# A change to a kernel

A Trainium2 kernel in Tile. Each change is traced through the code before it is run; then its result is given, and at the end why.

## The inputs

From the reference program:

~~~python
D_MODEL = 2048
BATCH = 1
SEQ = 256
DEPTH = 2
N_A_LAYERS = DEPTH // 2
N_B_LAYERS = DEPTH - N_A_LAYERS
CHUNK = 128
A_EXPAND = 2
A_WIDTH = A_EXPAND * D_MODEL
A_GROUPS = 8
A_GROUP_DIM = A_WIDTH // A_GROUPS
B_HEADS = 16
B_HEAD_DIM = D_MODEL // B_HEADS
B_WIDTH = B_HEADS * B_HEAD_DIM
Q_BLOCK = 128
DN_ALPHA = (2.0 * DEPTH) ** 0.25
DN_BETA = (8.0 * DEPTH) ** -0.25
LN_EPS = 1e-5
kernel_name = "yoco_gmlp_stickbreaking_deepnorm"
_drawn_inputs = setup_inputs
def setup_inputs(seed: int = 0) -> dict:
    key = jax.random.key(seed)
    ks = jax.random.split(key, 16)
    f32 = jnp.float32
    x = jax.random.normal(ks[0], (BATCH, SEQ, D_MODEL), f32)
    a_w_in = jax.random.normal(ks[1], (N_A_LAYERS, D_MODEL, 3 * A_WIDTH), f32) * D_MODEL ** -0.5
    a_b_in = 0.02 * jax.random.normal(ks[2], (N_A_LAYERS, 3 * A_WIDTH), f32)
    a_vln_g = 1.0 + 0.02 * jax.random.normal(ks[3], (N_A_LAYERS, A_WIDTH), f32)
    a_vln_b = 0.02 * jax.random.normal(ks[4], (N_A_LAYERS, A_WIDTH), f32)
    a_w_s = jax.random.normal(ks[5], (N_A_LAYERS, A_GROUPS, CHUNK, CHUNK), f32) * CHUNK ** -0.5
    a_b_s = 1.0 + 0.02 * jax.random.normal(ks[6], (N_A_LAYERS, A_GROUPS, CHUNK), f32)
    a_w_out = jax.random.normal(ks[7], (N_A_LAYERS, A_WIDTH, D_MODEL), f32) * (A_WIDTH ** -0.5 * DN_BETA)
    kv_w = jax.random.normal(ks[8], (D_MODEL, 2 * B_WIDTH), f32) * D_MODEL ** -0.5
    b_w_in = jax.random.normal(ks[9], (N_B_LAYERS, D_MODEL, 2 * B_WIDTH), f32) * D_MODEL ** -0.5
    b_w_out = jax.random.normal(ks[10], (N_B_LAYERS, B_WIDTH, D_MODEL), f32) * (B_WIDTH ** -0.5 * DN_BETA)
    ln_g = 1.0 + 0.02 * jax.random.normal(ks[11], (DEPTH, D_MODEL), f32)
    ln_b = 0.02 * jax.random.normal(ks[12], (DEPTH, D_MODEL), f32)
    return {"x": x, "a_w_in": a_w_in, "a_b_in": a_b_in, "a_vln_g": a_vln_g, "a_vln_b": a_vln_b,
            "a_w_s": a_w_s, "a_b_s": a_b_s, "a_w_out": a_w_out, "kv_w": kv_w,
            "b_w_in": b_w_in, "b_w_out": b_w_out, "ln_g": ln_g, "ln_b": ln_b}
def setup_inputs(seed=0):
    import zlib
    import numpy as np
    out = dict(_drawn_inputs(seed))
    spreads = {}
    factors = {'a_b_in': 8.0, 'a_vln_g': 8.0, 'a_vln_b': 8.0, 'a_b_s': 8.0}
    for name, (base, spread) in spreads.items():
        noise = np.random.default_rng([zlib.crc32(name.encode()), seed]).standard_normal(out[name].shape)
        drawn = base * np.exp(spread * noise) if base else spread * noise
        out[name] = __import__('jax').numpy.asarray(drawn.astype(out[name].dtype))
    for name, factor in factors.items():
        out[name] = (out[name] * factor).astype(out[name].dtype)
    return out
~~~

## The kernel

This version passes the check below.

~~~python
from contextlib import ExitStack
from itertools import zip_longest
import concourse.bass as bass
import concourse.tile as tile
from concourse import mybir
from concourse.masks import make_identity
from concourse._compat import with_exitstack
F32 = mybir.dt.float32
F32R = mybir.dt.float32r
AF = mybir.ActivationFunctionType
ALU = mybir.AluOpType
PSUM = bass.MemoryType.PSUM
P = 128
D = 2048
S = 256
NTOK = S // P
AW = 4096
G = 8
NT = 512
KD = D // P
KA = AW // P
HEADS = 16
HPT = NT // P
ALPHA = 4.0 ** 0.25
EPS = 1e-5
SCALE = float(P) ** -0.5
CK = 2
WB = 5
HPINS = {6: (0, 1)}
TAIL = 7
HEAD = 7
ACT_M = (1, 3)
PINS = {4: (0, 1), 5: (2, 3)}
WARM = 5
NP = 2
def plan(nk, hooks={}):
    each = (nk - 2 * NP) // CK
    steps = ["P1", "Q5", "P2", 1, "P6", 1, "U3", "P7", 1, 1, "Q3"] + [1] * (each - 4) + [0, "Q4"] + [0] * (each - 1)
    return [x for i, s in enumerate(steps) for x in [s, *hooks.get(i, ())]]
@with_exitstack
def trunk_kernel(ctx, tc, x, xT, w_in, b_in, vln_g, vln_b, w_sT, b_sT, w_out, kv_w, bw_in, bw_out, ln_g, ln_b, ln_gT, ln_bT, out):
    nc = tc.nc
    const = ctx.enter_context(tc.tile_pool(name="const", bufs=1))
    lead = ctx.enter_context(tc.tile_pool(name="lead", bufs=1))
    wraw = ctx.enter_context(tc.tile_pool(name="wraw", bufs=6))
    wspl = ctx.enter_context(tc.tile_pool(name="wspl", bufs=WB))
    big = ctx.enter_context(tc.tile_pool(name="big", bufs=25))
    bcp = ctx.enter_context(tc.tile_pool(name="bcp", bufs=3))
    small = ctx.enter_context(tc.tile_pool(name="small", bufs=2))
    ps_acc = ctx.enter_context(tc.tile_pool(name="ps_acc", bufs=4, space=PSUM))
    ps_aux = ctx.enter_context(tc.tile_pool(name="ps_aux", bufs=4, space=PSUM))
    uid = [0]
    def nm(s):
        uid[0] += 1
        return f"{s}_{uid[0]}"
    def big_tile(shape, dt, s):
        return big.tile(shape, dt, tag="big", name=nm(s))
    def aux(s):
        return ps_aux.tile([P, NT], F32, tag="aux", name=nm(s))
    def acc_bank(s):
        return ps_acc.tile([P, NT], F32, tag="acc", name=nm(s))
    last_w = []
    def bcast(row, q=nc.gpsimd, after=None):
        t = bcp.tile([P, NT], F32, tag="bc", name=nm("bc"))
        d = q.dma_start(t, row.partition_broadcast(P))
        if after:
            order(after, d)
        return t
    def split(hi, lo, src):
        h = nc.scalar.copy(hi, src)
        return h, nc.vector.tensor_tensor(out=lo, in0=src, in1=hi.bitcast(F32), op=ALU.subtract)
    def order(*ins):
        for a, b in zip(ins, ins[1:]):
            tc.add_manual_dep(b.ins, a.ins.name,
                              mybir.DependencyInfo(mybir.DependencyClass.NoSync, mybir.DependencyReason.DATA),
                              reason="issue order")
    def mm3(acc, ah, al, bh, bl, start, stop, **kw):
        first = nc.tensor.matmul(acc, lhsT=ah, rhs=bh, start=start, stop=False, **kw)
        nc.tensor.matmul(acc, lhsT=ah, rhs=bl, start=False, stop=False, **kw)
        nc.tensor.matmul(acc, lhsT=al, rhs=bh, start=False, stop=stop, **kw)
        return first
    lead.tile([P, P // 8], F32, name="pad")
    xTh = lead.tile([P, KD, S], F32R, name="xTh")
    xTl = lead.tile([P, KD, S], F32R, name="xTl")
    ident = lead.tile([P, P], F32, name="ident")
    ntri = lead.tile([P, P], F32R, name="ntri")
    nones = lead.tile([P, P], F32R, name="nones")
    make_identity(nc, ident)
    zrow = big_tile([P, 512], F32, "zrow")
    nc.vector.memset(zrow, 0.0)
    eps_t = const.tile([P, 1], F32, name="eps_t")
    nc.vector.memset(eps_t, EPS)
    lut = small.tile([P, 1], F32, tag="lut", name="lut", bufs=1)
    nc.scalar.activation(lut, eps_t, AF.Gelu_apprx_tanh)
    wz = big_tile([P, 512], F32R, "wz")
    nc.vector.tensor_copy(wz, zrow)
    warm = aux("warm")
    for i in range(WARM):
        nc.tensor.matmul(warm[:, 0:512], lhsT=wz[:, 0:P], rhs=wz, start=(i == 0), stop=(i == WARM - 1))
    def load_chunk(wv, c, col0, spill=False, ahead=None):
        r = wraw.tile([P, CK, NT], F32, tag="raw", name=nm("raw"))
        src = wv[:, c * CK : (c + 1) * CK, col0 : col0 + NT]
        if not ahead:
            last_w[:] = [nc.sync.dma_start(r, src)]
        if spill:
            wh, wl = big_tile([P, CK, NT], F32R, "wh"), big_tile([P, CK, NT], F32R, "wl")
        else:
            wh = wspl.tile([P, CK, NT], F32R, tag="wh", name=nm("wh"))
            wl = wspl.tile([P, CK, NT], F32R, tag="wl", name=nm("wl"))
        if ahead:
            steps = []
            for j in range(CK):
                x_split = ahead(j - CK)
                nc.sync.dma_start(r[:, j, :], src[:, j, :])
                steps += [split(wh[:, j, :], wl[:, j, :], r[:, j, :]), x_split]
            for engine in zip(*steps):
                order(*engine)
        else:
            split(wh, wl, r)
        return wh, wl
    def gemm(w, col0, nk, stat, evac, tail=0, head=0, ahead=None, halves=False, cuts=1, after=None):
        w_ = NT // cuts
        accs = [ps_acc.tile([P, w_ if tok else NT], F32, tag="acc", name=nm("acc")) for tok in range(NTOK)]
        wv = w.rearrange("(k p) n -> p k n", p=P)
        nch = nk // CK
        wh, wl = [None] * nch, [None] * nch
        def load(c):
            halve = halves and c == 0
            if ahead and not halve:
                ahead(c)
            wh[c], wl[c] = load_chunk(wv, c, col0, spill=nch - tail <= c < nch - WB or c < head - WB, ahead=ahead if halve else None)
        full = [(slice(0, NT), accs[0])], [(slice(0, w_), accs[1])]
        for i in range(1, cuts):
            full[1].append((slice(i * w_, (i + 1) * w_), ps_aux.tile([P, w_], F32, tag="aux", name=nm("acc"))))
        def use(c, toks, pieces=full):
            first = None
            for j in range(CK):
                k = c * CK + j
                sh, sl = stat(k)
                for tok in toks:
                    ts = slice(tok * P, (tok + 1) * P)
                    for cs, acc in pieces[tok]:
                        m = mm3(acc, sh[:, ts], sl[:, ts], wh[c][:, j, cs], wl[c][:, j, cs],
                                start=(k == 0), stop=(k == nk - 1))
                        first = first or m
            return first
        both = list(range(NTOK))
        for c in range(head):
            if c < head - WB:
                load(c)
            else:
                with tc.issue_after(after[0][0] if c < 6 else after[1][0]):
                    load(c)
            first = use(c, [0])
            for m in HPINS.get(c, ()):
                order(after[1][1][m], first)
        for c in range(head):
            use(c, [1])
        for c in range(head, nch - tail):
            load(c)
            use(c, both)
        for c in range(nch - tail, nch):
            load(c)
            use(c, [0])
        if tail:
            pins = evac(0, accs[0]) or {}
            for cs, acc in full[1]:
                for c in range(nch - tail, nch):
                    first = use(c, [1], (None, [(cs, acc)]))
                    for t in pins.get(c - (nch - tail), ()):
                        order(t, first)
                evac(1, acc, cs)
        else:
            for tok in both:
                evac(tok, accs[tok])
    kw = dict(skip_group_check=True)
    def a_forms(h, l, p):
        raw = big_tile([P, 2 * p, S], F32, "ar")
        nc.vector.tensor_tensor(out=raw, in0=h.bitcast(F32), in1=l.bitcast(F32), op=ALU.add)
        a11, a21, a12, a22 = [raw[:, k * p : (k + 1) * p, t * P : (t + 1) * P] for k in range(2) for t in range(2)]
        f = big_tile([P, 4, p, P], F32, "af")
        fh, fl = big_tile([P, 4, p, P], F32R, "afh"), big_tile([P, 4, p, P], F32R, "afl")
        for i, (a, b, op) in enumerate([(a21, a22, ALU.subtract), (f[:, 0], a11, ALU.subtract),
                                        (a11, a21, ALU.subtract), (a12, f[:, 1], ALU.add)]):
            nc.vector.tensor_tensor(out=f[:, i], in0=a, in1=b, op=op)
        split(fh, fl, f)
        return fh, fl
    def block(w, cols, nk, stat, forms, p, plan, snap, final):
        wv = w.rearrange("(k p) n -> p k n", p=P)
        b = [None] * 4
        def bank(i):
            if b[i] is None:
                b[i] = (aux if i in (1, 2) else acc_bank)("acc")
                return b[i], True
            return b[i], False
        def load(k, half):
            r = wraw.tile([P, CK, NT], F32, tag="raw", name=nm("raw"))
            nc.sync.dma_start(r[:, 0:p, :], wv[:, k : k + p, cols[half] : cols[half] + NT])
            return r[:, 0:p, :]
        def add(dst, src):
            nc.vector.tensor_tensor(out=dst, in0=dst, in1=src, op=ALU.add)
        raw = {}
        def product(i, src, a):
            wh = wspl.tile([P, CK, NT], F32R, tag="wh", name=nm("wh"))
            wl = wspl.tile([P, CK, NT], F32R, tag="wl", name=nm("wl"))
            split(wh[:, 0:p, :], wl[:, 0:p, :], src)
            acc, new = bank(i)
            for j in range(p):
                ah, al = a(j)
                mm3(acc, ah, al, wh[:, j, :], wl[:, j, :], new and j == 0, j == p - 1, **kw)
            return acc
        def quarter(k0, tok):
            def a(j):
                return tuple(t[:, tok * P : (tok + 1) * P] for t in stat(k0 + j))
            return a
        def form(i):
            return lambda j: (forms[0][:, i, j, :], forms[1][:, i, j, :])
        def P1():
            raw["x"], raw["y"], raw["z"] = load(0, 0), load(0, 1), load(p, 1)
            snap("P1", product(1, raw["x"], quarter(0, 0)))
            add(raw["x"], raw["y"])
        def Q5():
            snap("Q5", product(2, raw["x"], form(0)))
            add(raw["x"], raw["z"])
        def U3():
            add(raw["y"], raw["z"])
        def P2():
            raw["w"] = load(p, 0)
            product(0, raw["w"], quarter(p, 0))
        def P6():
            snap("P6", product(1, raw["x"], form(1)))
            add(raw["x"], raw["w"])
        def P7():
            snap("P7", product(1, raw["y"], form(2)))
        def Q3():
            product(2, raw["z"], form(3))
        def Q4():
            product(1, raw["x"], quarter(p, 1))
        steps = dict(P1=P1, Q5=Q5, P2=P2, P6=P6, U3=U3, P7=P7, Q3=Q3, Q4=Q4)
        left = {h: [2 * p + c * CK for c in range((nk - 2 * p) // CK)] for h in (0, 1)}
        def use(half, k0, wh, wl, toks):
            first = None
            for j in range(CK):
                k = k0 + j
                sh, sl = stat(k)
                for tok in toks:
                    ts = slice(tok * P, (tok + 1) * P)
                    acc, new = bank(2 * half + tok)
                    m = mm3(acc, sh[:, ts], sl[:, ts], wh[:, j, :], wl[:, j, :], new, k == nk - 1, **kw)
                    first = first or m
            return first
        for s in plan:
            if callable(s) or isinstance(s, str):
                steps.get(s, s)()
                continue
            k = left[s].pop(0)
            wh, wl = load_chunk(wv, k // CK, cols[s])
            use(s, k, wh, wl, (1, 0) if s else (0, 1))
            if not left[s]:
                for tok in range(NTOK):
                    final(tok, s, b[2 * s + tok])
    snapped = []
    def bias_block(w, cols, nk, stat, forms, p, plan, dst, then):
        def snap(name, acc):
            d = dst(*dict(P1=(0, 0), Q5=(1, 1), P6=(0, 1), P7=(1, 1))[name])
            snapped[:] = [nc.vector.tensor_tensor(out=d, in0=d, in1=acc, op=ALU.add if name in ("P1", "Q5") else ALU.subtract)]
        def final(tok, half, acc):
            d = dst(tok, half)
            nc.vector.tensor_tensor(out=d, in0=d, in1=acc, op=ALU.add)
            then(tok, half)
        block(w, cols, nk, stat, forms, p, plan, snap, final)
    def rsqrt_var(mv, s, fill=None):
        ve = small.tile([P, 1], F32, tag="ve", name=nm("ve"))
        nc.vector.tensor_scalar(out=ve, in0=mv[:, 1:2], scalar1=EPS, scalar2=None, op0=ALU.add)
        sd = small.tile([P, 1], F32, tag="sd", name=nm("sd"))
        nc.scalar.activation(sd, ve, AF.Sqrt)
        y0 = small.tile([P, 1], F32, tag="y0", name=nm("y0"))
        fillers = fill() if fill else []
        chain = [nc.vector.reciprocal(y0, sd)]
        t = small.tile([P, 1], F32, tag="nt", name=nm("nt"))
        chain.append(nc.vector.tensor_scalar(out=t, in0=y0, scalar1=y0, scalar2=ve, op0=ALU.mult, op1=ALU.mult))
        t2 = small.tile([P, 1], F32, tag="nt2", name=nm("nt2"))
        chain.append(nc.vector.tensor_scalar(out=t2, in0=t, scalar1=-0.5, scalar2=1.5, op0=ALU.mult, op1=ALU.add))
        y1 = small.tile([P, 1], F32, tag="y1", name=nm(s))
        chain.append(nc.vector.tensor_tensor(out=y1, in0=y0, in1=t2, op=ALU.mult))
        order(*[i for pair in zip_longest(fillers, chain) for i in pair if i is not None])
        return y1, chain[-1]
    def aggregate(stats, s, fill=None):
        mv = small.tile([P, 2], F32, tag="mv", name=nm("mv"))
        nc.vector.bn_aggr(mv, stats)
        return mv, *rsqrt_var(mv, s, fill and (lambda: fill(mv)))
    def ln_apply(dst, src, mv, rstd, g, b):
        nc.vector.scalar_tensor_tensor(out=dst, in0=src, scalar=mv[:, 0:1], in1=g, op0=ALU.subtract, op1=ALU.mult)
        nc.vector.scalar_tensor_tensor(out=dst, in0=dst, scalar=rstd, in1=b, op0=ALU.mult, op1=ALU.add)
    xTv = xT.rearrange("(k p) t -> p k t", p=P)
    def load_xT(a, b, q):
        xr = big_tile([P, b - a, S], F32, "xTr")
        q.dma_start(xr, xTv[:, a:b, :])
        for i in range(a, b, 2):
            e = min(i + 2, b)
            done = split(xTh[:, i:e, :], xTl[:, i:e, :], xr[:, i - a : e - a, :])
        return done
    def xstat(k):
        return xTh[:, k, :], xTl[:, k, :]
    def x_ahead(c):
        if c < 0:
            return load_xT(c + CK, c + CK + 1, nc.scalar)
        else:
            load_xT(c * CK, (c + 1) * CK, nc.sync)
    def bias_tile(s, c, q):
        t = big_tile([P, NTOK, NT], F32, s)
        for tok in range(NTOK):
            q.dma_start(t[:, tok, :], b_in[c : c + NT].partition_broadcast(P))
        return t
    vt = []
    vstats = big_tile([P, NTOK, G, 6], F32, "vstats")
    for n in range(2):
        v = big_tile([P, NTOK, NT], F32, "v")
        vt.append(v)
        bias = []
        def ahead(c, n=n, bias=bias):
            if n == 0 and c < 0:
                return x_ahead(c)
            if n == 0:
                x_ahead(c)
            if c == 5:
                bias.append(bcast(b_in[AW + n * NT : AW + (n + 1) * NT], nc.sync, after=last_w[0]))
        def evac_v(tok, acc, v=v, bias=bias, n=n):
            nc.vector.tensor_tensor(out=v[:, tok, :], in0=acc, in1=bias[0], op=ALU.add)
            nc.scalar.activation(v[:, tok, :], v[:, tok, :], AF.Gelu_apprx_tanh)
            nc.vector.bn_stats(vstats[:, tok, n, :], v[:, tok, :])
        gemm(w_in, AW + n * NT, KD, xstat, evac_v, ahead=ahead, halves=n == 0)
        if n == 0:
            xforms = a_forms(xTh[:, 0 : 2 * NP, :], xTl[:, 0 : 2 * NP, :], NP)
    for n in range(2, G, 2):
        pair = [bias_tile("v", AW + (n + i) * NT, nc.sync) for i in range(2)]
        vt += pair
        def v_then(tok, half, pair=pair, n=n):
            d = pair[1 - half][:, tok, :]
            nc.scalar.activation(d, d, AF.Gelu_apprx_tanh)
            nc.vector.bn_stats(vstats[:, tok, n + 1 - half, :], d)
        bias_block(w_in, (AW + (n + 1) * NT, AW + n * NT), KD, xstat, xforms, NP, plan(KD),
                   lambda tok, half, pair=pair: pair[1 - half][:, tok, :], v_then)
    wsh = big_tile([P, G, P], F32R, "wsh")
    wsl = big_tile([P, G, P], F32R, "wsl")
    wsr = big_tile([P, G, P], F32, "wsr")
    nc.sync.dma_start(wsr, w_sT.rearrange("g s t -> s g t"))
    nc.gpsimd.affine_select(out=wsr, in_=wsr, pattern=[[0, G], [1, P]], base=0, channel_multiplier=-1,
                            compare_op=ALU.is_ge, fill=0.0)
    split(wsh, wsl, wsr)
    bs = const.tile([P, G], F32, name="bs")
    nc.sync.dma_start(bs, b_sT)
    vmv, vrs = [], []
    def v_stats():
        for tok in range(NTOK):
            m, r, _ = aggregate(vstats[:, tok, :, :], f"vrs{tok}")
            m2 = const.tile([P, 2], F32, name=f"vmv{tok}")
            r2 = const.tile([P, 1], F32, name=f"vrstd{tok}")
            nc.vector.tensor_copy(m2, m)
            nc.vector.tensor_copy(r2, r)
            vmv.append(m2)
            vrs.append(r2)
    zTh, zTl = [], []
    vsp = {}
    def v_norm(n):
        gam = bcast(vln_g[n * NT : (n + 1) * NT])
        bet = bcast(vln_b[n * NT : (n + 1) * NT])
        v = vt[n]
        vsp[n] = vh, vl = big_tile([P, NTOK, NT], F32R, "vh"), big_tile([P, NTOK, NT], F32R, "vl")
        with tc.issue_after(snapped[0].ins):
            for tok in range(NTOK):
                ln_apply(v[:, tok, :], v[:, tok, :], vmv[tok], vrs[tok], gam, bet)
                split(vh[:, tok, :], vl[:, tok, :], v[:, tok, :])
    def z_transpose(gt):
        zh = big_tile([P, HPT, S], F32R, "zh")
        zl = big_tile([P, HPT, S], F32R, "zl")
        zTh.append(zh)
        zTl.append(zl)
        for half in range(2):
            tp = aux("ztp")
            for kk in range(2):
                for tok in range(NTOK):
                    c = (2 * half + kk) * P
                    nc.tensor.transpose(out=tp[:, (kk * NTOK + tok) * P : (kk * NTOK + tok + 1) * P],
                                        in_=gt[:, tok, c : c + P], identity=ident)
            hs = slice(2 * half, 2 * half + 2)
            split(zh[:, hs, :], zl[:, hs, :], tp.rearrange("p (k t) -> p k t", k=2))
    zforms = []
    def z_forms():
        zforms.extend(a_forms(zTh[0], zTl[0], NP))
    after_block = []
    for n in range(G):
        cols = (2 * AW + n * NT, n * NT)
        gt, u = [bias_tile(t, c, nc.gpsimd) for t, c in zip("gu", cols)]
        def ug_then(tok, half, gt=gt, u=u, n=n):
            if half:
                vh, vl = vsp[n]
                nc.scalar.activation(u[:, tok, :], u[:, tok, :], AF.Gelu_apprx_tanh)
                mp = aux("mix")
                mm3(mp, wsh[:, n, :], wsl[:, n, :], vh[:, tok, :], vl[:, tok, :], True, True)
                nc.vector.scalar_tensor_tensor(out=u[:, tok, :], in0=mp, scalar=bs[:, n : n + 1], in1=u[:, tok, :],
                                               op0=ALU.add, op1=ALU.mult)
            else:
                nc.scalar.activation(gt[:, tok, :], gt[:, tok, :], AF.Silu)
                nc.vector.tensor_tensor(out=gt[:, tok, :], in0=gt[:, tok, :], in1=u[:, tok, :], op=ALU.mult)
        hooks = {3: after_block, 9: [v_stats] * (n == 0) + [lambda n=n: v_norm(n)], 16: [z_forms] * (n == G - 1)}
        bias_block(w_in, cols, KD, xstat, xforms, NP, plan(KD, hooks),
                   lambda tok, half, gt=gt, u=u: (gt, u)[half][:, tok, :], ug_then)
        after_block = [lambda gt=gt: z_transpose(gt)]
    def residual_gemm(w, nk, stat, forms, rt, layer, finish, fill=None, cuts=1, hooks={}):
        groups = 3 + cuts
        stats = [small.tile([P, groups, 6], F32, tag=f"st{tok}{cuts}", name=nm("st"), bufs=1) for tok in range(NTOK)]
        gb, evacs = [], []
        def load_gb():
            for m in range(4):
                cs = slice(m * NT, (m + 1) * NT)
                lt = big_tile([P, 2, NT], F32, "lgb")
                g, b = lt[:, 0, :], lt[:, 1, :]
                nc.gpsimd.dma_start(g, ln_g[layer, cs].partition_broadcast(P))
                nc.gpsimd.dma_start(b, ln_b[layer, cs].partition_broadcast(P))
                gb.append((g, b))
        def snap(name, acc, n):
            tok, half = dict(P1=(0, 0), Q5=(1, 1), P6=(0, 1), P7=(1, 1))[name]
            r = rt[n + 1 - half][:, tok, :]
            if name == "P7":
                nc.vector.tensor_tensor(out=r, in0=r, in1=acc, op=ALU.subtract)
            else:
                nc.vector.scalar_tensor_tensor(out=r, in0=r, scalar=ALPHA, in1=acc, op0=ALU.mult,
                                               op1=ALU.subtract if name == "P6" else ALU.add)
        for n in range(4):
            last = n == 3
            paired = n < 2
            def evac(tok, acc, cs=slice(0, NT), n=n, last=last, paired=paired):
                r = rt[n][:, tok, cs]
                with tc.high_priority():
                    if paired and (tok, n % 2) != (1, 1):
                        nc.vector.tensor_tensor(out=r, in0=r, in1=acc, op=ALU.add)
                    else:
                        nc.vector.scalar_tensor_tensor(out=r, in0=r, scalar=ALPHA, in1=acc, op0=ALU.mult, op1=ALU.add)
                    if last and cuts > 1 and tok == 0:
                        for i in range(cuts):
                            nc.vector.bn_stats(stats[tok][:, n + i, :], rt[n][:, tok, i * NT // cuts : (i + 1) * NT // cuts])
                    else:
                        nc.vector.bn_stats(stats[tok][:, n + cs.start * cuts // NT, :], r)
                    if last and cs.stop == NT:
                        mv, rstd, ins = aggregate(stats[tok], "lrs", fill and (lambda mv: fill(tok, mv, gb)))
                        return finish(tok, mv, rstd, gb, ins)
            if not paired:
                if last:
                    load_gb()
                gemm(w, n * NT, nk, stat, evac, tail=TAIL if last else 0, cuts=cuts if last else 1)
            elif n % 2:
                ends = evacs.pop(), evac
                block(w, (n * NT, (n - 1) * NT), nk, stat, forms, NP, plan(nk, hooks),
                      lambda name, acc, n=n: snap(name, acc, n - 1),
                      lambda tok, half, acc, ends=ends: ends[1 - half](tok, acc))
            else:
                evacs.append(evac)
        return gb
    xv = x.rearrange("(c p) n -> p c n", p=P)
    rt = []
    for n in range(4):
        r = big_tile([P, NTOK, NT], F32, "r")
        nc.gpsimd.dma_start(r, xv[:, :, n * NT : (n + 1) * NT])
        rt.append(r)
    gT = const.tile([P, KD], F32, name="gT")
    bT = const.tile([P, KD], F32, name="bT")
    nc.gpsimd.dma_start(gT, ln_gT)
    nc.gpsimd.dma_start(bT, ln_bT)
    anchor = []
    def center(tok, mv, gb, m):
        r = rt[m][:, tok, :]
        return nc.vector.scalar_tensor_tensor(out=r, in0=r, scalar=mv[:, 0:1], in1=gb[m][0], op0=ALU.subtract, op1=ALU.mult)
    def fill1(tok, mv, gb):
        return [center(tok, mv, gb, m) for m in range(1)]
    def finish1(tok, mv, rstd, gb, ins):
        last = []
        anchor.append((ins.ins, last))
        for m in range(4):
            r = rt[m][:, tok, :]
            g, b = gb[m]
            with tc.issue_after(ins.ins):
                if m in ACT_M:
                    nc.vector.tensor_scalar(out=r, in0=r, scalar1=mv[:, 0:1], scalar2=rstd, op0=ALU.subtract, op1=ALU.mult)
                else:
                    if m >= 1:
                        center(tok, mv, gb, m)
                    nc.vector.scalar_tensor_tensor(out=r, in0=r, scalar=rstd, in1=b, op0=ALU.mult, op1=ALU.add)
            tp = aux("xtp")
            for kk in range(4):
                c = slice(kk * P, (kk + 1) * P)
                t = nc.tensor.transpose(out=tp[:, c], in_=r[:, c], identity=ident)
            last.append(t)
            if m in ACT_M:
                xf = bcp.tile([P, NT], F32, tag="bc", name=nm("xf"))
                for kk in range(4):
                    c, k = slice(kk * P, (kk + 1) * P), 4 * m + kk
                    nc.scalar.activation(xf[:, c], tp[:, c], AF.Identity, scale=gT[:, k : k + 1], bias=bT[:, k : k + 1])
                tp = xf
            ks, ts = slice(4 * m, 4 * m + 4), slice(tok * P, (tok + 1) * P)
            split(xTh[:, ks, ts], xTl[:, ks, ts], tp.rearrange("p (k t) -> p k t", k=4))
        return {c: [last[m] for m in ms] for c, ms in PINS.items()}
    def zstat(k):
        return zTh[k // HPT][:, k % HPT, :], zTl[k // HPT][:, k % HPT, :]
    gb0 = residual_gemm(w_out, KA, zstat, zforms, rt, 0, finish1, fill=fill1, hooks={3: after_block})
    tri_f = bcp.tile([P, P], F32, tag="bc", name="tri_f")
    nc.vector.memset(tri_f, -1.0)
    nc.vector.tensor_copy(nones, tri_f)
    nc.gpsimd.affine_select(out=tri_f, in_=tri_f, pattern=[[-1, P]], base=0, channel_multiplier=1,
                            compare_op=ALU.is_ge, fill=0.0)
    nc.vector.tensor_copy(ntri, tri_f)
    SC = S + P
    CUMSUM = {3: 0, 5: 1}
    def padded(s):
        t = big_tile([P, 2, NT], F32R, s)
        nc.vector.tensor_copy(t[:, :, 0:P], zero)
        return t
    zero = big_tile([P, 2, P], F32, "zero")
    nc.vector.memset(zero, 0.0)
    def scratch(s, w):
        return bcp.tile([P, 2, w], F32, tag="bc", name=nm(s))
    def diag(t):
        for h in range(2):
            d = t[:, h, 0:S].rearrange("p (c w) -> p c w", w=P)
            nc.gpsimd.affine_select(out=d, in_=d, pattern=[[0, 2], [1, P]], base=-1, channel_multiplier=-1,
                                    compare_op=ALU.is_ge, fill=0.0)
    sps, wts = [], []
    def gemm_T(w, col0, evac, hook=None):
        accs = [ps_acc.tile([P, NT], F32, tag="acc", name=nm("acc")) for _ in range(2)]
        wv = w.rearrange("(k p) n -> p k n", p=P)
        for c in range(KD // CK):
            wh, wl = load_chunk(wv, c, col0)
            first = None
            for i in range(HPT):
                o = accs[i // 2][:, (i % 2) * S : (i % 2 + 1) * S]
                for j in range(CK):
                    k = c * CK + j
                    cs = slice(i * P, (i + 1) * P)
                    m = mm3(o, wh[:, j, cs], wl[:, j, cs], xTh[:, k, :], xTl[:, k, :],
                            start=(k == 0 and i % 2 == 0), stop=(k == KD - 1), **kw)
                    first = first or m
            if hook:
                hook(c, first)
        for i in range(2):
            evac(slice(2 * i, 2 * i + 2), accs[i].rearrange("p (h t) -> p h t", h=2))
    def scores(i, qT, kT):
        (qh, ql), (kh, kl) = qT, kT
        zps = []
        sp = scratch("sp", SC)
        for hh in range(2):
            h = 2 * i + hh
            zp = aux("zp")
            mm3(zp[:, 0:S], kh[:, h, P:S], kl[:, h, P:S], qh[:, h, :], ql[:, h, :], True, False, **kw)
            mm3(zp[:, S : 2 * S], kh[:, h, 0:P], kl[:, h, 0:P], qh[:, h, :], ql[:, h, :], False, False, **kw)
            nc.scalar.activation(sp[:, hh, :], zp[:, P:NT], AF.Abs)
            zps.append(zp)
        nc.scalar.activation(sp, sp, AF.Exp, scale=-1.0)
        nc.scalar.activation(sp, sp, AF.Ln, bias=1.0)
        for hh in range(2):
            nc.vector.scalar_tensor_tensor(out=sp[:, hh, :], in0=zps[hh][:, P:NT], scalar=0.0, in1=sp[:, hh, :],
                                           op0=ALU.max, op1=ALU.add)
        diag(sp)
        return zps, sp
    def weights(zps, sp, i, after):
        sph, spl = sps
        split(sph[:, :, P:NT], spl[:, :, P:NT], sp)
        w = scratch("w", SC)
        for hh, zp in enumerate(zps):
            for s_ in (sph, spl):
                m = nc.tensor.matmul(zp[:, P:NT], lhsT=ntri, rhs=s_[:, hh, P:NT], start=False, stop=False, **kw)
                order(after, m)
            for s_ in (sph, spl):
                m = nc.tensor.matmul(zp[:, S : 2 * S], lhsT=nones, rhs=s_[:, hh, 0:S], start=False, stop=s_ is spl, **kw)
                order(after, m)
            nc.scalar.activation(w[:, hh, :], zp[:, P:NT], AF.Exp)
        diag(w)
        split(wts[i][0][:, :, P:NT], wts[i][1][:, :, P:NT], w)
    def weighted(i, v, sg, z2h, z2l):
        vh, vl = v
        wh, wl = wts[i]
        op = aux("op")
        for hh in range(2):
            h = 2 * i + hh
            hs = slice(h * P, (h + 1) * P)
            o = op[:, hh * S : (hh + 1) * S]
            mm3(o, vh[:, 0, hs], vl[:, 0, hs], wh[:, hh, S:NT], wl[:, hh, S:NT], hh == 0, False, **kw)
            mm3(o, vh[:, 1, hs], vl[:, 1, hs], wh[:, hh, 0:S], wl[:, hh, 0:S], False, hh == 1, **kw)
        z2 = scratch("z2", S)
        i2 = slice(2 * i, 2 * i + 2)
        nc.vector.tensor_tensor(out=z2, in0=op.rearrange("p (h t) -> p h t", h=2), in1=sg[:, i2, :], op=ALU.mult)
        split(z2h[:, i2, :], z2l[:, i2, :], z2)
    z2s = []
    for j in range(4):
        v = big_tile([P, NTOK, NT], F32R, "avh"), big_tile([P, NTOK, NT], F32R, "avl")
        gemm(kv_w, D + j * NT, KD, xstat, lambda tok, acc, v=v: split(v[0][:, tok, :], v[1][:, tok, :], acc),
             head=HEAD if j == 0 else 0, after=anchor)
        if j == 0:
            sps += [padded("sph"), padded("spl")]
            wts += [(padded("wth"), padded("wtl")) for _ in range(HPT // 2)]
        kT = big_tile([P, HPT, S], F32R, "kTh"), big_tile([P, HPT, S], F32R, "kTl")
        gemm_T(kv_w, j * NT, lambda i, acc, kT=kT: split(kT[0][:, i, :], kT[1][:, i, :], acc))
        qT = big_tile([P, HPT, S], F32R, "qTh"), big_tile([P, HPT, S], F32R, "qTl")
        def evac_q(i, acc, qT=qT):
            h, l = qT[0][:, i, :], qT[1][:, i, :]
            nc.scalar.mul(h, acc, SCALE)
            nc.vector.scalar_tensor_tensor(out=l, in0=acc, scalar=SCALE, in1=h.bitcast(F32), op0=ALU.mult, op1=ALU.subtract)
        gemm_T(bw_in, j * NT, evac_q)
        if j == 0:
            for m in ACT_M:
                (g, b), r = gb0[m], rt[m]
                for t, op in ((g, ALU.mult), (b, ALU.add)):
                    nc.vector.tensor_tensor(out=r, in0=r, in1=t.unsqueeze(1).to_broadcast([P, NTOK, NT]), op=op)
        pre = nc.scalar.preload_act_table_set("natural_log_exp_and_others")
        tc.keep_in_program_order(pre)
        zz = [scores(i, qT, kT) for i in range(HPT // 2)]
        def hook(c, first, zz=zz):
            if c in CUMSUM:
                weights(*zz[CUMSUM[c]], CUMSUM[c], first)
        sg = big_tile([P, HPT, S], F32, "sg")
        gemm_T(bw_in, D + j * NT, lambda i, acc, sg=sg: nc.scalar.activation(sg[:, i, :], acc, AF.Silu), hook)
        z2h, z2l = big_tile([P, HPT, S], F32R, "z2h"), big_tile([P, HPT, S], F32R, "z2l")
        z2s.append((z2h, z2l))
        for i in range(HPT // 2):
            weighted(i, v, sg, z2h, z2l)
        if j == 0:
            z2forms = a_forms(z2h, z2l, NP)
    def z2stat(k):
        h, l = z2s[k // HPT]
        return h[:, k % HPT, :], l[:, k % HPT, :]
    ov = out.rearrange("(c p) n -> p c n", p=P)
    def fill2(tok, mv, gb):
        return [center(tok, mv, gb, m) for m in range(3)]
    def finish2(tok, mv, rstd, gb, ins):
        steps = [ins]
        for m in range(4):
            r, b = rt[m][:, tok, :], gb[m][1]
            w_ = NT // 2 if m == 3 else NT
            for c in range(0, NT, w_):
                cs = slice(c, c + w_)
                steps.append(nc.vector.scalar_tensor_tensor(out=r[:, cs], in0=r[:, cs], scalar=rstd, in1=b[:, cs],
                                                            op0=ALU.mult, op1=ALU.add))
                nc.sync.dma_start(ov[:, tok, m * NT + c : m * NT + c + w_], r[:, cs])
            if m + 3 < 4:
                steps.append(center(tok, mv, gb, m + 3))
        order(*steps)
    residual_gemm(bw_out, KD, z2stat, z2forms, rt, 1, finish2, fill=fill2, cuts=2)
_INS = ["x", "xT", "w_in", "b_in", "vln_g", "vln_b", "w_sT", "b_sT", "w_out", "kv_w", "bw_in", "bw_out", "ln_g", "ln_b", "ln_gT", "ln_bT"]
def kernel(x, a_w_in, a_b_in, a_vln_g, a_vln_b, a_w_s, a_b_s, a_w_out, kv_w, b_w_in, b_w_out, ln_g, ln_b):
    import numpy as np
    import concourse.bacc as bacc
    from concourse.bass_utils import run_bass_kernel_spmd
    c = np.ascontiguousarray
    x = np.asarray(x)
    arrays = {
        "x": c(x[0]),
        "xT": c(x[0].T),
        "w_in": c(a_w_in[0]),
        "b_in": c(a_b_in[0]),
        "vln_g": c(a_vln_g[0]),
        "vln_b": c(a_vln_b[0]),
        "w_sT": c(np.asarray(a_w_s)[0].transpose(0, 2, 1)),
        "b_sT": c(np.asarray(a_b_s)[0].T),
        "w_out": c(a_w_out[0]),
        "kv_w": c(kv_w),
        "bw_in": c(b_w_in[0]),
        "bw_out": c(b_w_out[0]),
        "ln_g": c(ln_g),
        "ln_b": c(ln_b),
        "ln_gT": c(np.asarray(ln_g)[0].reshape(KD, P).T),
        "ln_bT": c(np.asarray(ln_b)[0].reshape(KD, P).T),
    }
    nc = bacc.Bacc("TRN2", target_bir_lowering=False, num_devices=1)
    args = [nc.dram_tensor(f"in_{n}", arrays[n].shape, mybir.dt.from_np(arrays[n].dtype), kind="ExternalInput").ap()
            for n in _INS]
    args.append(nc.dram_tensor("out_0", (S, D), F32, kind="ExternalOutput").ap())
    with tile.TileContext(nc, schedule_with_timeline_sim=True) as tc:
        trunk_kernel(tc, *args)
    r = run_bass_kernel_spmd(nc, [{f"in_{n}": arrays[n] for n in _INS}], core_ids=[0])
    return r.results[0]["out_0"].reshape(1, S, D)
~~~

## The check

Each version is built for the chip and then run in the instruction-level simulator with its race detector on. The run must end, and the outputs must be finite and agree with the reference within bounds. A version can fail by a data race, a semaphore race, a deadlock, NaN or inf, wrong values, a read of memory that it has not written, or a refusal by the build. The simulator fills memory that was never written with NaN and refuses most reads of bytes that still belong to an earlier tile. Tile gives a tile its slot at its first write; tiles of one tag take their slots in the order in which the code first writes them, while other ready work may be reordered; a deadlock over slots is found when the kernel is built.

## Change 1, to the kernel above

~~~diff
--- before.py
+++ after.py
@@ -28,6 +28,7 @@
 WB = 5
 HPINS = {6: (0, 1)}
 TAIL = 7
+LAST = 3
 HEAD = 7
 ACT_M = (1, 3)
 PINS = {4: (0, 1), 5: (2, 3)}
@@ -80,8 +81,8 @@
         nc.tensor.matmul(acc, lhsT=al, rhs=bh, start=False, stop=stop, **kw)
         return first
     lead.tile([P, P // 8], F32, name="pad")
-    xTh = lead.tile([P, KD, S], F32R, name="xTh")
-    xTl = lead.tile([P, KD, S], F32R, name="xTl")
+    xT2 = lead.tile([P, KD, 2, S], F32R, name="xT2")
+    xTh, xTl = xT2[:, :, 0, :], xT2[:, :, 1, :]
     ident = lead.tile([P, P], F32, name="ident")
     ntri = lead.tile([P, P], F32R, name="ntri")
     nones = lead.tile([P, P], F32R, name="nones")
@@ -307,10 +308,12 @@
             return load_xT(c + CK, c + CK + 1, nc.scalar)
         else:
             load_xT(c * CK, (c + 1) * CK, nc.sync)
-    def bias_tile(s, c, q):
+    def bias_tile(s, c, q, after=None):
         t = big_tile([P, NTOK, NT], F32, s)
         for tok in range(NTOK):
-            q.dma_start(t[:, tok, :], b_in[c : c + NT].partition_broadcast(P))
+            d = q.dma_start(t[:, tok, :], b_in[c : c + NT].partition_broadcast(P))
+            if after:
+                order(after, d)
         return t
     vt = []
     vstats = big_tile([P, NTOK, G, 6], F32, "vstats")
@@ -331,23 +334,28 @@
             nc.vector.bn_stats(vstats[:, tok, n, :], v[:, tok, :])
         gemm(w_in, AW + n * NT, KD, xstat, evac_v, ahead=ahead, halves=n == 0)
         if n == 0:
+            ahead_v = [bias_tile("v", AW + (n + i) * NT, nc.sync) for i in range(2, 4)]
             xforms = a_forms(xTh[:, 0 : 2 * NP, :], xTl[:, 0 : 2 * NP, :], NP)
+    wsh = big_tile([P, G, P], F32R, "wsh")
+    wsl = big_tile([P, G, P], F32R, "wsl")
     for n in range(2, G, 2):
-        pair = [bias_tile("v", AW + (n + i) * NT, nc.sync) for i in range(2)]
+        pair = list(ahead_v)
         vt += pair
+        def next_v(n=n):
+            if n + 2 < G:
+                ahead_v[:] = [bias_tile("v", AW + (n + i) * NT, nc.sync, after=last_w[0]) for i in range(2, 4)]
+            else:
+                wsr = big_tile([P, G, P], F32, "wsr")
+                order(last_w[0], nc.sync.dma_start(wsr, w_sT.rearrange("g s t -> s g t")))
+                nc.gpsimd.affine_select(out=wsr, in_=wsr, pattern=[[0, G], [1, P]], base=0, channel_multiplier=-1,
+                                        compare_op=ALU.is_ge, fill=0.0)
+                split(wsh, wsl, wsr)
         def v_then(tok, half, pair=pair, n=n):
             d = pair[1 - half][:, tok, :]
             nc.scalar.activation(d, d, AF.Gelu_apprx_tanh)
             nc.vector.bn_stats(vstats[:, tok, n + 1 - half, :], d)
-        bias_block(w_in, (AW + (n + 1) * NT, AW + n * NT), KD, xstat, xforms, NP, plan(KD),
+        bias_block(w_in, (AW + (n + 1) * NT, AW + n * NT), KD, xstat, xforms, NP, plan(KD, {14: [next_v]}),
                    lambda tok, half, pair=pair: pair[1 - half][:, tok, :], v_then)
-    wsh = big_tile([P, G, P], F32R, "wsh")
-    wsl = big_tile([P, G, P], F32R, "wsl")
-    wsr = big_tile([P, G, P], F32, "wsr")
-    nc.sync.dma_start(wsr, w_sT.rearrange("g s t -> s g t"))
-    nc.gpsimd.affine_select(out=wsr, in_=wsr, pattern=[[0, G], [1, P]], base=0, channel_multiplier=-1,
-                            compare_op=ALU.is_ge, fill=0.0)
-    split(wsh, wsl, wsr)
     bs = const.tile([P, G], F32, name="bs")
     nc.sync.dma_start(bs, b_sT)
     vmv, vrs = [], []
@@ -525,24 +533,34 @@
             nc.gpsimd.affine_select(out=d, in_=d, pattern=[[0, 2], [1, P]], base=-1, channel_multiplier=-1,
                                     compare_op=ALU.is_ge, fill=0.0)
     sps, wts = [], []
-    def gemm_T(w, col0, evac, hook=None):
-        accs = [ps_acc.tile([P, NT], F32, tag="acc", name=nm("acc")) for _ in range(2)]
+    def gemm_T(w, col0, pool, evac, hook=None):
+        accs = [pool("acc") for _ in range(HPT)]
         wv = w.rearrange("(k p) n -> p k n", p=P)
-        for c in range(KD // CK):
-            wh, wl = load_chunk(wv, c, col0)
+        nch = KD // CK
+        chunks = [None] * nch
+        def use(c, i):
+            wh, wl = chunks[c]
             first = None
-            for i in range(HPT):
-                o = accs[i // 2][:, (i % 2) * S : (i % 2 + 1) * S]
-                for j in range(CK):
-                    k = c * CK + j
-                    cs = slice(i * P, (i + 1) * P)
-                    m = mm3(o, wh[:, j, cs], wl[:, j, cs], xTh[:, k, :], xTl[:, k, :],
-                            start=(k == 0 and i % 2 == 0), stop=(k == KD - 1), **kw)
-                    first = first or m
+            for j in range(CK):
+                k = c * CK + j
+                cs = slice(i * P, (i + 1) * P)
+                m = nc.tensor.matmul(accs[i], lhsT=wh[:, j, cs], rhs=xT2[:, k, :, :], start=(k == 0), stop=False, **kw)
+                first = first or m
+                nc.tensor.matmul(accs[i][:, 0:S], lhsT=wl[:, j, cs], rhs=xTh[:, k, :], start=False, stop=(k == KD - 1), **kw)
+            return first
+        for c in range(nch - LAST):
+            chunks[c] = load_chunk(wv, c, col0)
+            first = [use(c, i) for i in range(HPT)][0]
             if hook:
                 hook(c, first)
-        for i in range(2):
-            evac(slice(2 * i, 2 * i + 2), accs[i].rearrange("p (h t) -> p h t", h=2))
+        for c in range(nch - LAST, nch):
+            chunks[c] = load_chunk(wv, c, col0)
+        for i in range(HPT):
+            for c in range(nch - LAST, nch):
+                use(c, i)
+            t = scratch("half", S)[:, 0, :]
+            nc.scalar.copy(t, accs[i][:, S : 2 * S])
+            evac(i, accs[i][:, 0:S], t)
     def scores(i, qT, kT):
         (qh, ql), (kh, kl) = qT, kT
         zps = []
@@ -598,13 +616,17 @@
             sps += [padded("sph"), padded("spl")]
             wts += [(padded("wth"), padded("wtl")) for _ in range(HPT // 2)]
         kT = big_tile([P, HPT, S], F32R, "kTh"), big_tile([P, HPT, S], F32R, "kTl")
-        gemm_T(kv_w, j * NT, lambda i, acc, kT=kT: split(kT[0][:, i, :], kT[1][:, i, :], acc))
+        def evac_k(i, acc, t, kT=kT):
+            nc.vector.tensor_tensor(out=t, in0=acc, in1=t, op=ALU.add)
+            split(kT[0][:, i, :], kT[1][:, i, :], t)
+        gemm_T(kv_w, j * NT, aux, evac_k)
         qT = big_tile([P, HPT, S], F32R, "qTh"), big_tile([P, HPT, S], F32R, "qTl")
-        def evac_q(i, acc, qT=qT):
+        def evac_q(i, acc, t, qT=qT):
             h, l = qT[0][:, i, :], qT[1][:, i, :]
-            nc.scalar.mul(h, acc, SCALE)
-            nc.vector.scalar_tensor_tensor(out=l, in0=acc, scalar=SCALE, in1=h.bitcast(F32), op0=ALU.mult, op1=ALU.subtract)
-        gemm_T(bw_in, j * NT, evac_q)
+            nc.vector.tensor_tensor(out=t, in0=acc, in1=t, op=ALU.add)
+            nc.scalar.mul(h, t, SCALE)
+            nc.vector.scalar_tensor_tensor(out=l, in0=t, scalar=SCALE, in1=h.bitcast(F32), op0=ALU.mult, op1=ALU.subtract)
+        gemm_T(bw_in, j * NT, acc_bank, evac_q)
         if j == 0:
             for m in ACT_M:
                 (g, b), r = gb0[m], rt[m]
@@ -617,7 +639,10 @@
             if c in CUMSUM:
                 weights(*zz[CUMSUM[c]], CUMSUM[c], first)
         sg = big_tile([P, HPT, S], F32, "sg")
-        gemm_T(bw_in, D + j * NT, lambda i, acc, sg=sg: nc.scalar.activation(sg[:, i, :], acc, AF.Silu), hook)
+        def evac_g(i, acc, t, sg=sg):
+            nc.vector.tensor_tensor(out=t, in0=acc, in1=t, op=ALU.add)
+            nc.scalar.activation(sg[:, i, :], t, AF.Silu)
+        gemm_T(bw_in, D + j * NT, acc_bank, evac_g, hook)
         z2h, z2l = big_tile([P, HPT, S], F32R, "z2h"), big_tile([P, HPT, S], F32R, "z2l")
         z2s.append((z2h, z2l))
         for i in range(HPT // 2):
~~~

### Trace

1. Hunks in order.
   - `LAST = 3` is new.
   - `xTh`/`xTl` become views of `xT2`, [128, 16, 2, 256].
   - `bias_tile` gains `after`.
   - The bias tiles of the v pairs are loaded a block earlier, and `wsh`, `wsl`, `wsr` move into `next_v`, hooked at plan step 14 (tag "big").
   - `gemm_T` takes a PSUM pool, uses four banks, merges two products into one 512-column matmul, defers the last `LAST` chunks, and evacuates through a "bc" scratch.
   - `evac_k`, `evac_q` and `evac_g` take `t`, and the three callers change.

2. `xT2` bytes: 16·2·256·4 = 32768 per partition, equal to the two old tiles of 16·256·4 = 16384 each, so the lead pool keeps its size. `xTh[:, k, :]` is a 256-column row at offset k·512 and `xTl[:, k, :]` follows it at +256. `load_xT` and `finish1` write through these views under the same names. Partition stays dim 0. Slices such as `xTh[:, ks, ts]` keep the shape [128, 4, 128]. Every writer and reader reaches the same bytes.

3. Is `last_w[0]` set when `next_v` runs? `plan(16)` has each = 6. Its steps are P1, Q5, P2, 1, P6, 1, U3, P7, 1, 1, Q3, 1, 1, 0, Q4, then five 0s. Index 14 is Q4, and index 13 is a numbered step whose `load_chunk` without `ahead` sets `last_w`. The ordering edge therefore points from an earlier Sync DMA to a later one, so no cycle comes from it.

4. Are the v pairs the right ones? After n == 0, `range(2, 4)` with n = 0 gives groups 2 and 3. In block n = 2 the hook loads n+2 and n+3, that is 4 and 5. Block 4 loads 6 and 7, and block 6 takes the `else` branch. `pair = list(ahead_v)` copies the list, so `ahead_v[:] = ...` does not change the pair still in use. `vt` receives v0, v1 and then three pairs, in index order.

5. Slots of "big" (25 of them, 4 KiB each). In block 6 the live tiles are `vstats`, eight v tiles, `afh`, `afl`, `wsh`, `wsl` and `wsr`: 14. `wsh`/`wsl` are created early but take slots only at the split in `next_v`, and `wsr` is written just before them. Their readers come much later, as before. The g/u phase enters with the same residents as the passing version. No slot cycle shows here.
   `affine_select` on `wsr` is in SBUF, legal for GpSimd, and precedes the split that reads it.

6. PSUM in `gemm_T`. Each `accs[i]` is 512 fp32 = 2048 bytes, one bank, meeting the one-bank limit of the Trainium skill's "PSUM — Partial Sum Buffer". For k = 0, the first matmul has start set and covers all 512 columns. The second adds into columns 0:256, where the bits are now set. Middle k adds to both parts. At k = 15 the last write is again the 256-column one. Each bank has one start, so no other group's bits are cleared.
   The sums are 0:256 = wh·xh + wl·xh and 256:512 = wh·xl. Adding them gives the old three-term product. The moving operand `xT2[:, k, :, :]` is [128, 2, 256], 512 contiguous elements against 512 output columns, so the counts agree.

7. Banks per j: `gemm` takes two acc banks, the k product four aux, the q product four acc, scores four aux (`zp`), and the gate product four acc. Each pool has four, and each user is evacuated before the next one in code order. `weighted` needs an aux bank for `op`. The `zp` banks of i = 0 end with `weights`, so one can be freed.

8. Evacuation: `nc.scalar.copy(t, accs[i][:, S:2S])` writes the whole of `t`. The Vector add then reads one PSUM operand and `t` from SBUF, and a single PSUM input is legal. The scratch tile is 2·256·4 = 2048 bytes in a "bc" slot whose largest tile is `scratch("sp", SC)`, 3072 bytes. Only row 0 of the tile is used, both for write and read. The tag's tiles share the three slots.

9. The chunk loops: nch = 16/2 = 8. The first loop is `range(nch - LAST)`, so c = 0, 1, 2, 3, 4. The deferred chunks are 5, 6, 7, three pairs of weights held at once, within `WB = 5` slots of "wh" and "wl". For each i every k is seen once, since 0..4 and 5..7 cover all.

10. Is `hook(c, first)` still called for every c it needs? It is called only inside the first loop. The deferred loops load and `use` without a hook. The table is `CUMSUM = {3: 0, 5: 1}`, and no hunk alters it. The calls by hand:
    - c = 0, 1, 2: not in the table.
    - c = 3: `weights(*zz[0], 0, first)` runs.
    - c = 4: not in the table.
    - c = 5: in the old loop this ran `weights(*zz[1], 1, first)`. In the new code no hook call has c = 5.

    So `weights` for i = 1 is never emitted, for any j.

11. Who else writes `wts[1]`? `padded("wth")` and `padded("wtl")` write `t[:, :, 0:P]`, columns 0:128, from `zero`. The only other writer is `split(wts[i][0][:, :, P:NT], ...)` in `weights`, now called with i = 0 only. Columns 128:512 of both tiles of `wts[1]` have no writer in the whole program.

12. Who reads them? `weighted(1, ...)` at j = 0 runs `mm3(o, ..., wh[:, hh, S:NT], wl[:, hh, S:NT], ...)`, columns 256:512, with none written. The second `mm3` reads `wh[:, hh, 0:S]`, whose columns 128:256 are unwritten as well. The tiles took their slots at the zero writes of the padding. Those slots belong to a 25-slot tag reused by many tiles since the start of the kernel, so the bytes still belong to an earlier tile, or in a never-used slot hold NaN fill. The simulator refuses the former outright. No schedule changes this, because the writing instruction does not exist.

13. Does anything stop the kernel before this? With `weights` absent for i = 1, `zz[1]`'s scratch and `zp` banks end at the last access in `scores`, so they free earlier and cannot block a slot. Step 5 showed no slot cycle, and the PSUM counts of step 7 fit.

14. Weighing: the early loads, the view layout, the merged matmul and the evacuation each close. The missing second `weights` call is certain. The first expected symptom is the refused read of `wts[1]` columns 256:512 in the first `weighted(1)`. NaN from never-used memory is second, and a build deadlock is a remote third. The forecast is a failure by a read of unwritten bytes.

Verdict before the run: it reads memory that it has not written, or goes out of bounds (chance of passing: 3 in 100).

### Result

The version read memory that it had not written, or went out of bounds.

~~~text
RuntimeError: Attempt to read data for sbuf tensor wth_1110_5889 (id: 1030) accessed memory that's potentially conflicting with
  - zh_706_3709 (line 58, id: 655)
~~~

## Trying a fix

Steps 10 to 12 found it: `wth_1110_5889` (id 1030) is a `wts[1]` tile whose columns 128:512 lost their writer, and the bytes still belong to `zh_706_3709` (line 58, id 655), an earlier "big" tile. `CUMSUM` must name a chunk the hook visits; 4 is the last.

~~~diff
--- before.py
+++ after.py
@@ -519,5 +519,5 @@
     nc.vector.tensor_copy(ntri, tri_f)
     SC = S + P
-    CUMSUM = {3: 0, 5: 1}
+    CUMSUM = {3: 0, 4: 1}
     def padded(s):
         t = big_tile([P, 2, NT], F32R, s)
~~~

Chunks 3 and 4 both lie below nch - LAST = 5, so each half's `weights` runs once per j, before `weighted`. The second `w` can take the "bc" slot of the first `sp`, whose last reader is the first split; the four `zp` banks stay in aux while the gate product holds the four acc banks. No count grows. The remaining risk is a fault in the later j blocks or in the output values, which the stopped run did not reach. Chance of passing: 88 in 100.

The patched version passed the check.

The run confirms that the patched version ends with finite outputs within bounds; it was not run on a chip. The patch cures the fault: both `weights` calls are emitted for every j, and `LAST = 3` stays. It gives up one chunk of the spacing between them. The deferred loop, which calls no hook, is another place to mend. No hunk was tested alone.

## Why change 1 failed

The deciding rule, no read of bytes that belong to an earlier tile, is the checker's, shown by the message. Before the change one loop passed every chunk index to `hook`, so both keys of `CUMSUM` were met and each pair's columns were written before `weighted`. By the code a chip would multiply stale bytes of earlier tiles into heads 2 and 3 of each group: wrong output, not run.

The trace in hindsight. Step 10 decided it, by running c = 0 to 4 against the table, and steps 11 and 12 followed the missing write to its readers. The message confirms the first alternative of step 12, another tile's data, over NaN fill; that the run reached a read shows that the build found no slot deadlock, as steps 5, 7 and 13 expected. The message does not name the reading matmul, so the claim that `weighted(1)` at j = 0 comes first remains likely. Step 1 is wrong on one point that decides nothing: of the three tiles only `wsr` is created in `next_v`, while `wsh` and `wsl` are created before the loop over the pairs and only the split that writes them moves there, as step 5 says. The failing run compared no outputs; the patched version keeps the merged matmul of step 6 and passed with its values within bounds.

To carry over. When a loop that calls a hook by chunk index is split or shortened, list the indices still passed and compare them with every key of the table that the hook consults. For each missing key, look for the tile whose only writer it was.
